# A change to a kernel

A Trainium2 kernel in Tile. Each change is traced through the code before it is run; then its result is given, and at the end why.

## The inputs

From the reference program:

~~~python
D_MODEL = 1024
BATCH = 1
SEQ = 256
DEPTH = 2
CHUNK = 64
Q_BLOCK = 128
EPS = 1e-5
CONV_K = 4
D_MIX = D_MODEL
D_FF = 2816
DA_HEADS = 4
DA_QK = D_MODEL // 32
DA_V = 2 * DA_QK
DA_ROT = DA_QK // 4
ROPE_THETA = 500000.0
M_HEADS = 8
M_HEADDIM = 64
M_INNER = M_HEADS * M_HEADDIM
M_GROUPS = 2
M_STATE = 128
G_HEADS = 4
G_DK = 64
G_DV = 64
ALPHA = (2.0 * DEPTH) ** 0.25
BETA_INIT = (8.0 * DEPTH) ** -0.25
IN_SIZES = (DA_HEADS * 2 * DA_QK, DA_HEADS * 2 * DA_QK, DA_HEADS * DA_V,
            M_INNER, M_INNER + 2 * M_GROUPS * M_STATE, M_HEADS,
            G_HEADS * G_DK, G_HEADS * G_DK, G_HEADS * G_DV, G_HEADS * G_DV, G_HEADS, G_HEADS)
D_IN = sum(IN_SIZES)
IN_SPLITS = tuple(int(s) for s in np.cumsum(IN_SIZES)[:-1])
kernel_name = 'chunk_causal_hybrid_head_groups'
_drawn_inputs = setup_inputs
def setup_inputs(seed: int = 0) -> dict:
    key = jax.random.key(seed)
    ks = iter(jax.random.split(key, 40))
    f32 = jnp.float32
    L = DEPTH
    def nrm(shape, scale):
        return jax.random.normal(next(ks), shape, f32) * scale
    def gain(shape):
        return 1.0 + nrm(shape, 0.02)
    def dt_bias_init(shape):
        u = jax.random.uniform(next(ks), shape, f32, minval=math.log(1e-3), maxval=math.log(1e-1))
        dt = jnp.exp(u)
        return dt + jnp.log(-jnp.expm1(-dt))
    def a_log_init(shape):
        return jnp.log(jax.random.uniform(next(ks), shape, f32, minval=1.0, maxval=16.0))
    return {
        'x': jax.random.normal(next(ks), (BATCH, SEQ, D_MODEL), f32),
        'ffn1_w_gu': nrm((L, D_MODEL, 2 * D_FF), D_MODEL ** -0.5),
        'ffn1_w_down': nrm((L, D_FF, D_MODEL), D_FF ** -0.5 * BETA_INIT),
        'ln1_g': gain((L, D_MODEL)),
        'ln1_b': nrm((L, D_MODEL), 0.02),
        'w_in': nrm((L, D_MODEL, D_IN), D_MODEL ** -0.5),
        'da_lambda': nrm((L, 4, DA_QK), 0.1),
        'da_subln_w': gain((L, DA_V)),
        'm_conv_w': nrm((L, CONV_K, M_INNER + 2 * M_GROUPS * M_STATE), CONV_K ** -0.5),
        'm_conv_b': nrm((L, M_INNER + 2 * M_GROUPS * M_STATE), 0.02),
        'm_dt_bias': dt_bias_init((L, M_HEADS)),
        'm_A_log': a_log_init((L, M_HEADS)),
        'm_D': gain((L, M_HEADS)),
        'm_norm_w': gain((L, M_INNER)),
        'g_conv_w': nrm((L, CONV_K, 2 * G_HEADS * G_DK + G_HEADS * G_DV), CONV_K ** -0.5),
        'g_A_log': a_log_init((L, G_HEADS)),
        'g_dt_bias': dt_bias_init((L, G_HEADS)),
        'g_norm_w': gain((L, G_DV)),
        'w_out': nrm((L, D_MIX, D_MODEL), D_MIX ** -0.5 * BETA_INIT),
        'ln2_g': gain((L, D_MODEL)),
        'ln2_b': nrm((L, D_MODEL), 0.02),
        'ffn2_w_gu': nrm((L, D_MODEL, 2 * D_FF), D_MODEL ** -0.5),
        'ffn2_w_down': nrm((L, D_FF, D_MODEL), D_FF ** -0.5 * BETA_INIT),
        'ln3_g': gain((L, D_MODEL)),
        'ln3_b': nrm((L, D_MODEL), 0.02),
    }
def setup_inputs(seed=0):
    import zlib
    import numpy as np
    out = dict(_drawn_inputs(seed))
    spreads = {}
    factors = {'da_lambda': 5.69,
     'da_subln_w': 8.0,
     'm_conv_b': 5.442,
     'm_D': 8.0,
     'm_norm_w': 7.591,
     'g_A_log': 4.391,
     'g_norm_w': 8.0}
    for name, (base, spread) in spreads.items():
        noise = np.random.default_rng([zlib.crc32(name.encode()), seed]).standard_normal(out[name].shape)
        drawn = base * np.exp(spread * noise) if base else spread * noise
        out[name] = __import__('jax').numpy.asarray(drawn.astype(out[name].dtype))
    for name, factor in factors.items():
        out[name] = (out[name] * factor).astype(out[name].dtype)
    return out
~~~

## The kernel

This version passes the check below. Parts that the changes do not touch are left out, as marked.

~~~python
import math
from contextlib import ExitStack
import numpy as np
import concourse.bass as bass
import concourse.tile as tile
from concourse import mybir
from concourse._compat import with_exitstack
F32 = mybir.dt.float32
F32R = mybir.dt.float32r
AF = mybir.ActivationFunctionType
ALU = mybir.AluOpType
AX = mybir.AxisListType
PE = mybir.EngineType.PE
P = 128
SEQ = 256
D = 1024
DFF = 2816
L = 2
KD = D // P
NCH = DFF // 256
EPS = 1e-5
ALPHA = (2.0 * L) ** 0.25
CONV_K = 4
SP = 2
NBIG, NHALF, NH, NS = 15, 7, 7, 36
LAG = 5
TSC = 2
SLOW = 0.9
PACE = {}
WORD = (0, 1, 6, 7, 2, 3, 4, 5)
NW = LAG + 2
NRAW = 5
C_ID, C_UT, C_SL, C_M1, C_LV = 0, 128, 256, 384, 512
LEVELS = (2, 4, 8, 16, 32)
C_COS = C_LV + 64 * len(LEVELS)
C_SEL = C_COS + 2 * 16
C_N = C_SEL + 2
WIN = (
    ("dqk", ((0, 512),), None),
    ("gd", ((512, 256), (3336, 8), (2304, 8)), None),
    ("qk0", ((2568, 128), (2312, 128)), (0, 128)),
    ("qk1", ((2696, 128), (2440, 128)), (0, 128)),
    ("v", ((2824, 256),), (0, 128)),
    ("m00", ((1280, 256),), (0, 128)),
    ("m01", ((1536, 256),), (0, 128)),
    ("m10", ((1792, 256),), (0, 128)),
    ("m11", ((2048, 256),), (0, 128)),
    ("mz", ((768, 512),), None),
    ("gz", ((3080, 256),), None),
)
def lambda_init(layer):
    return 0.8 - 0.6 * math.exp(-0.3 * layer)
def constants():
    c = np.zeros((P, C_N), np.float32)
    i = np.arange(P)
    c[:, C_ID : C_ID + P] = np.eye(P)
    c[:, C_UT : C_UT + P] = i[:, None] <= i[None, :]
    c[:, C_SL : C_SL + P] = i[:, None] > i[None, :]
    c[:, C_M1 : C_M1 + P] = -1.0 * ((i[:, None] + 1 == i[None, :]) & (i[:, None] % 2 == 0))
    for n, s in enumerate(LEVELS):
        cols = i[(i // s) % 2 == 0]
        rows = ((i // s) % 2 == 1)[:, None] & (i[:, None] // (2 * s) == cols[None, :] // (2 * s))
        c[:, C_LV + 64 * n : C_LV + 64 * (n + 1)] = rows
    freq = np.float32(500000.0) ** (-np.arange(0, 8, 2, dtype=np.float32) / np.float32(8))
    ang = np.arange(SEQ, dtype=np.float32)[:, None] * freq[None, :]
    cos, sin = np.cos(ang), np.sin(ang)
    for b in range(2):
        r = slice(b * P, (b + 1) * P)
        at = C_COS + 16 * b
        c[:, at : at + 16] = np.concatenate([cos[r], cos[r], -sin[r], sin[r]], 1)
    c[:, C_SEL : C_SEL + 2] = i[:, None] // 64 == np.arange(2)[None, :]
    return c
class Kernel:
    def __init__(self, ctx, tc, a, out):
        self.tc, self.nc, self.a, self.out = tc, tc.nc, a, out
        pool = lambda name, bufs, **kw: ctx.enter_context(tc.tile_pool(name=name, bufs=bufs, **kw))
        self.const = pool("const", 1)
        self.raw_p = pool("raw", NRAW)
        self.wh_p = pool("wh", NW)
        self.wl_p = pool("wl", NW)
        self.xt_p = pool("xt", 4)
        self.big_p = pool("big", NBIG)
        self.w_p = pool("w", NHALF)
        self.h_p = pool("h", NH)
        self.s_p = pool("s", NS)
        self.gb_p = pool("gb", 1)
        psum = dict(space=bass.MemoryType.PSUM)
        self.ps_p = pool("ps", 4, **psum)
        self.aux_p = pool("aux", 4, **psum)
        self.n = 0
    def name(self, s):
        self.n += 1
        return f"{s}_{self.n}"
    def big(self, shape, name, dt=F32):
        assert int(np.prod(shape)) <= 1024
        return self.big_p.tile([P, *shape], dt, tag="big", name=self.name(name))
    def w(self, shape, name, dt=F32):
        assert int(np.prod(shape)) <= 512
        return self.w_p.tile([P, *shape], dt, tag="w", name=self.name(name))
    def h(self, b, shape, name, dt=F32):
        assert int(np.prod(shape)) <= 256
        return self.h_p.tile([P, *shape], dt, tag="h", name=self.name(name))
    def s(self, b, n, name):
        assert n <= 48
        t = self.s_p.tile([P, 48], F32, tag="s", name=self.name(name))
        return t[:, :n]
    def aux(self, b, name):
        return self.aux_p.tile([P, 512], F32, tag="aux", name=self.name(name))
    def ps(self, name):
        return self.ps_p.tile([P, 512], F32, tag="ps", name=self.name(name))
    def setup(self):
        nc, a = self.nc, self.a
        c = self.const
        self.x = [c.tile([P, D], F32, name=f"x{b}") for b in range(2)]
        cst = c.tile([P, C_N], F32, name="cst")
        nc.sync.dma_start(cst[:, 0:P], a["cst"][:, 0:P])
        self.load_x(0)
        self.cst = cst
        self.ident = cst[:, C_ID : C_ID + P]
        self.UT = cst[:, C_UT : C_UT + P]
        self.SL = cst[:, C_SL : C_SL + P]
        self.M1 = cst[:, C_M1 : C_M1 + P]
        self.sel = cst[:, C_SEL : C_SEL + 2]
        self.neghalf = c.tile([P, 16], F32, name="neghalf")
        nc.gpsimd.memset(self.neghalf, -0.5)
    def load_x(self, b):
        for n in range(2):
            s = slice(n * 512, (n + 1) * 512)
            self.nc.sync.dma_start(self.x[b][:, s], self.a["x"][0, b * P : (b + 1) * P, s])
    def setup_late(self):
        nc, a = self.nc, self.a
        c = self.const
        nc.sync.dma_start(self.cst[:, P:], a["cst"][:, P:])
        yield 2
        def bc(name, n, *aps):
            t = c.tile([P, n], F32, name=name)
            at = 0
            for ap in aps:
                nc.sync.dma_start(t[:, at : at + ap.shape[0]], ap.partition_broadcast(P))
                at += ap.shape[0]
            return t
        self.bias12, self.nA, self.mD, self.mnw, self.gnw, self.subw, self.nlam = ([] for _ in range(7))
        rows = c.tile([P, P], F32, name="convrows")
        for l in range(L):
            r0 = 64 * l
            nc.sync.dma_start(rows[r0 : r0 + 32], a["m_conv_w"][l].rearrange("k (t c) -> (k t) c", c=P))
            nc.sync.dma_start(rows[r0 + 32 : r0 + 40], a["m_conv_b"][l].rearrange("(t c) -> t c", c=P))
            nc.sync.dma_start(rows[r0 + 40 : r0 + 64], a["g_conv_w"][l].rearrange("k (t c) -> (k t) c", c=P))
            yield 2
            self.bias12.append(bc(f"bias12_{l}", 12, a["g_dt_bias"][l], a["m_dt_bias"][l]))
# ... lines 151 to 160 left out
        ps = self.aux(0, "cwps")
        nc.tensor.transpose(ps[:, :P], rows, self.ident)
        self.cw = c.tile([P, P], F32, name="cw")
        nc.vector.tensor_copy(self.cw, ps[:, :P])
        for l in range(L):
# ... lines 166 to 169 left out
            for m in range(2):
                q = self.h(0, [32], "lq")
                nc.vector.tensor_mul(q, lp[:, l, 2 * m, :], lp[:, l, 2 * m + 1, :])
                nc.vector.tensor_reduce(pr[:, m : m + 1], q, axis=AX.X, op=ALU.add)
            e = self.s(0, 2, "lexp")
            nc.scalar.activation(e, pr, AF.Exp)
            lam = c.tile([P, 1], F32, name=f"lam_{l}")
            nc.vector.tensor_sub(lam, e[:, 0:1], e[:, 1:2])
            nc.vector.tensor_scalar(lam, lam, lambda_init(l), None, op0=ALU.add)
            self.nlam.append(lam)
    def mm3(self, ps, xh, xl, ws, start, stop):
        mm = self.nc.tensor.matmul
        for p, (wh, wl) in zip(ps, ws):
            mm(p, lhsT=xh, rhs=wh, start=start, stop=False)
            mm(p, lhsT=xh, rhs=wl, start=False, stop=False)
            if stop:
                mm(p, lhsT=xl, rhs=wh, start=False, stop=True)
            self.clock += 3 * wh.free_size() / 2400
        if not stop:
            for p, (wh, wl) in zip(ps, ws):
                mm(p, lhsT=xl, rhs=wh, start=False, stop=False)
    def split_from(self, src, hi, lo):
        self.nc.scalar.copy(hi, src)
        self.nc.vector.tensor_tensor(lo, src, hi.bitcast(F32), op=ALU.subtract)
    def transposes(self, srcs, ps):
        for n, t in enumerate(srcs):
            self.nc.tensor.transpose(ps[:, n * P : (n + 1) * P], t, self.ident)
            self.clock += 0.107
    def load(self, u):
        nc = self.nc
        raw = self.raw_p.tile([P, 1024], F32, tag="raw", name=self.name("raw"))
        if u["kind"] in ("gu", "win"):
# ... lines 202 to 204 left out
            k0 = u["part"] * ks * P
            for c0, n in u["cols"]:
                nc.sync.dma_start(
                    t[:, :, at : at + n], u["w"][k0 : k0 + ks * P, c0 : c0 + n].rearrange("(k p) n -> p k n", p=P)
                )
                at += n
            u["n"] = ks * width
        else:
            nc.sync.dma_start(raw, u["w"][u["k"] * P : (u["k"] + 1) * P, :])
            u["n"] = 1024
        u["raw"] = raw
    def split(self, u):
        raw, n = u["raw"], u["n"]
        wh = self.wh_p.tile([P, 1024], F32R, tag="wh", name=self.name("wh"))
        wl = self.wl_p.tile([P, 1024], F32R, tag="wl", name=self.name("wl"))
        for i in range(SP):
            h = slice(i * n // SP, (i + 1) * n // SP)
            self.split_from(raw[:, h], wh[:, h], wl[:, h])
        u["wh"], u["wl"] = wh, wl
    def ready(self, u, b):
        if u["kind"] in ("gu", "win"):
            n = u["part"] * u["ks"] // 4
            return all((u["seg"], n, i) in self.xready for i in ((0, 1) if u["both"] else (b,)))
        return (u["k"] // 2, b) in (self.hT if u["kind"] == "down" else self.mT)
    def job(self, u, b):
        wh, wl = u["wh"], u["wl"]
        if u["kind"] in ("gu", "win"):
            width, ks = u["width"], u["ks"]
            g = u["group"]
            if u["part"] == 0:
                g["ps", b] = [self.ps("ps") for _ in range(len(u["tiles"]) // 2 if u["both"] else 1)]
            banks = g["ps", b]
            last = u["part"] == KD // ks - 1
            if u["both"]:
                for i, c0 in enumerate(u["tiles"]):
                    o = banks[i // 2][:, 256 * (i % 2) : 256 * (i % 2) + 256]
                    for kk in range(ks):
                        k = u["part"] * ks + kk
                        xh, xl = (t[:, :, k % 4, :] for t in self.xT[k // 4])
                        s = slice(kk * width + c0, kk * width + c0 + P)
                        end = last and kk == ks - 1
                        for n, (a, x) in enumerate(((wh[:, s], xh), (wh[:, s], xl), (wl[:, s], xh))):
# ... lines 247 to 250 left out
                        self.clock += 3 * 256 / 2400
                    if i < len(u["tiles"]) - 1:
                        self.step()
                if last:
                    self.spawn(u["then"](u, *banks))
                return
            ps = banks[0][:, :width]
            for kk in range(ks):
                k = u["part"] * ks + kk
                xh, xl = (t[:, b, k % 4, :] for t in self.xT[k // 4])
                s = slice(kk * width, (kk + 1) * width)
                self.mm3([ps], xh, xl, [(wh[:, s], wl[:, s])], k == 0, k == KD - 1)
            if last:
                self.spawn(u["then"](u, b, ps))
        else:
            if u["first"]:
                self.po[b] = [self.ps("po") for _ in range(2)]
            parts = self.hT if u["kind"] == "down" else self.mT
            t, kk = parts[u["k"] // 2, b], u["k"] % 2
            ws = [(wh[:, n * 512 : (n + 1) * 512], wl[:, n * 512 : (n + 1) * 512]) for n in range(2)]
# ... lines 271 to 276 left out
    def spawn(self, chain):
        self.chains.append([self.clock, chain, 0])
        self.go(self.chains[-1])
        self.chains = [c for c in self.chains if c[0] is not None]
    def go(self, c):
        rest = next(c[1], None)
        pace = PACE.get(c[1].__name__, (SLOW,))
        c[0] = None if rest is None else self.clock + pace[min(c[2], len(pace) - 1)] * rest
        c[2] += 1
    def step(self):
        for c in list(self.chains):
            if c[0] is not None and c[0] <= self.clock:
                self.go(c)
        self.chains = [c for c in self.chains if c[0] is not None]
    def mm(self, out, lhsT, rhs, start=True, stop=True):
        self.nc.tensor.matmul(out, lhsT=lhsT, rhs=rhs, start=start, stop=stop)
        self.clock += max(0.213, rhs.free_size() * 4 / 2400)
    def load_gb(self, g, bb):
        nc = self.nc
        tg = self.gb_p.tile([P, D], F32, tag="g", name=self.name("g"))
        tb = self.gb_p.tile([P, D], F32, tag="b", name=self.name("b"))
        nc.sync.dma_start(tg, g.partition_broadcast(P))
        nc.sync.dma_start(tb, bb.partition_broadcast(P))
        self.gb = (tg, tb)
    def norm(self, b, po, scale, seg, last):
# ... lines 302 to 319 left out
        if not last:
            yield 5.5
            yield from self.make_xT(b, seg + 1)
    def rsqrt(self, b, ap, mul, add, n):
        nc = self.nc
        t = self.s(b, n, "rs")
        nc.gpsimd.tensor_scalar(t, ap, mul, add, op0=ALU.mult, op1=ALU.add)
        r = self.s(b, n, "rsq")
        nc.gpsimd.tensor_tensor(r, t, self.neghalf[:, :n], op=ALU.pow)
        return r
    def make_xT(self, b, seg):
# ... lines 331 to 333 left out
        for n in range(2):
            ps = self.aux(b, "xps")
            self.transposes([x[:, (4 * n + k) * P : (4 * n + k + 1) * P] for k in range(4)], ps)
            if b == 0:
                self.next_xT.append(
                    [self.xt_p.tile([P, 2, 4, P], F32R, tag="xt", name=self.name(s)) for s in ("xh", "xl")]
# ... lines 340 to 345 left out
    def to_parts(self, t, b, src, name):
        ps = self.aux(b, name + "ps")
        self.transposes([src[:, k * P : (k + 1) * P] for k in range(2)], ps)
        self.split_from(ps[:, : 2 * P].rearrange("p (k t) -> p k t", k=2), t[:, b, 0], t[:, b, 1])
    def both_parts(self, srcs, name):
        ps = self.aux(0, name + "ps")
        self.transposes([src[:, k * P : (k + 1) * P] for src in srcs for k in range(2)], ps)
        t = self.big([2, 2, 2, P], name, F32R)
        ps = ps.rearrange("p (b k t) -> p b k t", b=2, k=2)
        self.split_from(ps, t[:, :, 0], t[:, :, 1])
        return t
# ... lines 357 to 369 left out
    def after_gu2(self, u, *banks):
        nc = self.nc
        tmp = self.big([2, 2, 256], "sghh")
        sg, hh = tmp[:, 0], tmp[:, 1]
        for j, ps in enumerate(banks):
            nc.scalar.activation(sg[:, j], ps[:, 0:256], AF.Silu)
            nc.vector.tensor_mul(hh[:, j], ps[:, 256:512], sg[:, j])
        t = self.big([2, 2, 2, P], "hT", F32R)
        self.split_from(hh.rearrange("p j (b t) -> p b j t", b=2), t[:, :, 0], t[:, :, 1])
        yield 1.0
        for b in range(2):
            self.hT[u["c"], b] = t[:, b]
    def after_win(self, u, *rest):
        return getattr(self, "after_" + u["name"])(u["l"], *rest)
    def until(self, *keys):
        while any(k not in self.mx for k in keys):
            yield 0.3
    def conv(self, l, ps, acc, tiles, kind, name):
        nc = self.nc
        c0 = 64 * l + (0 if kind == "m" else 40)
        nt = 8 if kind == "m" else 6
        x = ps.rearrange("p (i t) -> p i t", i=2)
        col = lambda k, t: self.cw[:, c0 + k * nt + t : c0 + k * nt + t + 1]
        before = self.w([2, 256], name + "tap")
        for i, t in enumerate(tiles):
            if kind == "m":
                bias = self.cw[:, c0 + 32 + t : c0 + 33 + t]
                nc.scalar.activation(acc[:, i], x[:, i], AF.Identity, scale=col(3, t), bias=bias)
            else:
                nc.scalar.activation(acc[:, i], x[:, i], AF.Copy, scale=col(3, t))
            nc.scalar.activation(before[:, i, 1:], x[:, i, 0:255], AF.Copy, scale=col(2, t))
        a = acc[:, :, 1:]
        nc.vector.tensor_add(a, a, before[:, :, 1:])
        for i, t in enumerate(tiles):
            for k in (1, 0):
                d = 3 - k
                nc.vector.scalar_tensor_tensor(
                    acc[:, i, d:], in0=x[:, i, 0 : 256 - d], scalar=col(k, t), in1=acc[:, i, d:],
                    op0=ALU.mult, op1=ALU.add,
                )
        nc.scalar.activation(acc, acc, AF.Silu)
    def after_gd(self, l, b, ps):
        nc = self.nc
        if b == 0:
            self.dv = self.w([2, 256], "dv")
            self.gates = self.s(b, 32, "gates")
        nc.scalar.copy(self.gates[:, 16 * b : 16 * b + 16], ps[:, 256:272])
        nc.scalar.copy(self.dv[:, b], ps[:, 0:256])
        if b == 1:
            self.spawn(self.decays(l, self.gates.rearrange("p (b n) -> p b n", b=2)))
        yield 0.5
        self.mx["dv", b] = True
    def decays(self, l, hv):
        nc = self.nc
        ve = nc.vector
        stt = ve.scalar_tensor_tensor
        two = lambda t: t.rearrange("p (b n) -> p b n", b=2)
        be = self.s(0, 8, "be")
        nc.scalar.activation(two(be), hv[:, :, 0:4], AF.Exp, scale=-1.0)
        u = self.s(0, 24, "u")
        ve.tensor_tensor(two(u), hv[:, :, 4:16], self.bias12[l].unsqueeze(1).to_broadcast([P, 2, 12]), op=ALU.add)
        e = self.s(0, 24, "e")
        nc.scalar.activation(e, u, AF.Abs)
        nc.scalar.activation(e, e, AF.Exp, scale=-1.0)
        ve.tensor_scalar(be, be, 1.0, None, op0=ALU.add)
        beta = self.s(0, 8, "beta")
        ve.reciprocal(beta, be)
        yield 0.5
        d = self.s(0, 24, "d")
        ve.tensor_scalar(d, e, 2.0, None, op0=ALU.add)
        ve.reciprocal(d, d)
        z = self.s(0, 24, "z")
# ... lines 442 to 446 left out
        for k in (15.0, 13.0, 11.0, 9.0, 7.0, 5.0, 3.0):
            stt(q, in0=q, scalar=1.0 / k, in1=z2, op0=ALU.add, op1=ALU.mult)
        stt(q, in0=q, scalar=1.0, in1=z, op0=ALU.add, op1=ALU.mult)
        ve.tensor_scalar(u, u, 0.0, None, op0=ALU.max)
        sp = self.s(0, 24, "sp")
        stt(sp, in0=q, scalar=2.0, in1=u, op0=ALU.mult, op1=ALU.add)
        a12 = self.s(0, 24, "a12")
        ve.tensor_tensor(two(a12), two(sp), self.nA[l].unsqueeze(1).to_broadcast([P, 2, 12]), op=ALU.mult)
        yield 4
        ps = self.aux(0, "csps")
        self.mm(ps[:, 0:24], lhsT=self.UT, rhs=a12)
        self.mm(ps[:, 24:48], lhsT=self.SL, rhs=a12)
        ecs = self.s(0, 48, "ecs")
        nc.scalar.activation(ecs, ps[:, 0:48], AF.Exp)
        self.mx.update(beta=beta, dt=two(sp)[:, :, 4:12], ecs=two(ecs[:, 0:24]), erev=two(ecs[:, 24:48]))
        for n in range(3):
            ex = self.big([2, 4, P], "ex")
            for b in range(2):
                r = self.w([4, P], "ar")
                at = 12 * b + 4 * n
                ve.tensor_tensor(
                    r,
                    a12[:, at : at + 4].unsqueeze(2).to_broadcast([P, 4, P]),
                    self.UT.unsqueeze(1).to_broadcast([P, 4, P]),
                    op=ALU.mult,
                )
                yield 0.7
                pd = self.aux(b, "dps")
                self.mm(pd, lhsT=self.SL, rhs=r.rearrange("p h l -> p (h l)"))
                nc.scalar.activation(ex[:, b].rearrange("p h l -> p (h l)"), pd, AF.Exp)
            yield 0.6
            if n == 0:
                e8 = ex.rearrange("p b h l -> p (b h) l")
                ve.tensor_tensor(e8, e8, self.UT.unsqueeze(1).to_broadcast([P, 8, P]), op=ALU.mult)
            self.mx["E", n] = ex
    def after_v(self, l, ps):
        nc = self.nc
        vT = self.w([2, 256], "vT")
        self.conv(l, ps, vT, (4, 5), "g", "gv")
        yield 4
        pv = self.aux(0, "vtok")
        self.transposes([vT[:, k, b * P : (b + 1) * P] for b in range(2) for k in range(2)], pv)
        v = self.w([8, 64], "gv")
        nc.scalar.copy(v.rearrange("p h d -> p (h d)"), pv)
        yield 0.5
        self.mx["gv"] = v
    def after_qk0(self, l, ps):
        self.qk, self.sq = self.big([4, 256], "qk"), self.big([4, 256], "sq")
        self.conv(l, ps, self.qk[:, 0:2], (2, 0), "g", "gqk")
        self.nc.scalar.activation(self.sq[:, 0:2], self.qk[:, 0:2], AF.Square)
        yield 0
    def after_qk1(self, l, ps):
        self.conv(l, ps, self.qk[:, 2:4], (3, 1), "g", "gqk")
        self.nc.scalar.activation(self.sq[:, 2:4], self.qk[:, 2:4], AF.Square)
        yield 5
        self.spawn(self.delta(l, self.qk, self.sq))
    def delta(self, l, qk, sq):
        nc = self.nc
        ve = nc.vector
        yield from self.until("beta")
        beta = self.mx["beta"]
        blk = lambda b: slice(b * P, (b + 1) * P)
        pss = self.aux(0, "ssps")
        for b in range(2):
            for i in range(4):
                at = 8 * b + 2 * i
                self.mm(pss[:, at : at + 2], lhsT=sq[:, i, blk(b)], rhs=self.sel)
        ss = self.s(0, 16, "ss")
        ve.tensor_scalar(ss, pss[:, 0:16], 1e-6, None, op0=ALU.add)
        r8 = self.s(0, 16, "r8")
        nc.gpsimd.tensor_tensor(r8, ss, self.neghalf, op=ALU.pow)
        yield from self.until(("E", 0))
        ecs, erev, E = self.mx["ecs"], self.mx["erev"], self.mx["E", 0]
        pick = lambda t, a: t.rearrange("p (c a i) -> p c a i", c=4, a=2)[:, :, a, :]
        pair = lambda t: t.rearrange("p (c i) -> p c i", c=4)
        d, nk, rq = self.s(0, 8, "d"), self.s(0, 8, "nk"), self.s(0, 8, "rq")
        ve.tensor_tensor(pair(d), pick(r8, 0), pick(r8, 0), op=ALU.mult)
        ve.tensor_mul(d, d, beta)
        ve.tensor_tensor(pair(nk), pick(r8, 0), pick(ss, 0), op=ALU.mult)
        ve.tensor_scalar(pair(rq), pick(r8, 1), 0.125, None, op0=ALU.mult)
        LA = []
        for b in range(2):
            t = self.big([2, 2, 2, P], "LA")
            pl = [self.aux(b, "laps") for _ in range(2)]
            for j in range(2):
                for p in range(2):
                    o = slice(64 * p, 64 * p + 64)
                    self.mm(
                        pl[p][:, 256 * j : 256 * j + 256],
                        lhsT=qk[o, 2 * j, blk(b)],
                        rhs=qk[o, 2 * j : 2 * j + 2, blk(b)],
                    )
            for p in range(2):
                for j in range(2):
                    hd = 2 * j + p
                    ve.scalar_tensor_tensor(
                        t[:, p, j],
                        in0=pl[p][:, 256 * j : 256 * j + 256].rearrange("p (a t) -> p a t", a=2),
                        scalar=d[:, 4 * b + hd : 4 * b + hd + 1],
                        in1=E[:, b, hd : hd + 1, :].to_broadcast([P, 2, P]),
                        op0=ALU.mult,
                        op1=ALU.mult,
                    )
            LA.append(t)
            yield 0.5
        b4 = lambda t: t.unsqueeze(2).to_broadcast([P, 4, 64])
        x4 = self.h(0, [4, 64], "x4")
        de = self.s(0, 4, "de")
        ve.tensor_mul(de, d[:, 0:4], erev[:, 0, 0:4])
        pk = self.aux(0, "ktok")
        self.transposes([qk[:, 0, 0:P], qk[:, 2, 0:P]], pk)
        ve.tensor_tensor(x4, pk[:, 0:256].rearrange("p (h d) -> p h d", h=4), b4(de), op=ALU.mult)
        TT = yield from self.inverse(LA)
        yield from self.until("gv")
        rhs = self.w([8, 64], "rhs")
        ve.tensor_tensor(rhs, self.mx["gv"], nk.unsqueeze(2).to_broadcast([P, 8, 64]), op=ALU.mult)
        ne = self.s(0, 4, "ne")
        ve.tensor_scalar(ne, ecs[:, 1, 0:4], -1.0, None, op0=ALU.mult)
        go = self.w([8, 64], "go")
        oS = self.h(1, [4, 64], "oS")
        S = self.h(0, [2, 64], "S")
        for b in range(2):
            if b == 1:
                pr = [self.aux(b, "rps") for _ in range(2)]
                for a in range(2):
                    for j in range(2):
                        for p in range(2):
                            o = slice(64 * p, 64 * p + 64)
                            at = 128 * a + 64 * j
                            self.mm(pr[p][:, at : at + 64], lhsT=qk[o, 2 * j + a, blk(1)], rhs=S[o, j, :])
                for p in range(2):
                    for j in range(2):
                        hd = 2 * j + p
                        ve.scalar_tensor_tensor(
                            rhs[:, 4 + hd],
                            in0=pr[p][:, 64 * j : 64 * j + 64],
                            scalar=ne[:, hd : hd + 1],
                            in1=rhs[:, 4 + hd],
                            op0=ALU.mult,
                            op1=ALU.add,
                        )
                for p in range(2):
                    ve.tensor_tensor(
                        oS[:, p::2, :],
                        pr[p][:, 128:256].rearrange("p (j d) -> p j d", j=2),
                        ecs[:, 1, p:4:2].unsqueeze(2).to_broadcast([P, 2, 64]),
                        op=ALU.mult,
                    )
                yield 1.8
            vnew = self.h(b, [4, 64], "vnew")
            pn = self.aux(b, "vnps")
            for hd in range(4):
                self.mm(pn[:, 64 * hd : 64 * hd + 64], lhsT=TT[:, 4 * b + hd, :], rhs=rhs[:, 4 * b + hd, :])
            nc.scalar.copy(vnew.rearrange("p h d -> p (h d)"), pn[:, 0:256])
            yield 0.8
            if b == 0:
                pS = self.aux(b, "sps")
                for hd in range(4):
                    o = slice(64 * (hd % 2), 64 * (hd % 2) + 64)
                    j = hd // 2
                    self.mm(pS[o, 64 * j : 64 * j + 64], lhsT=x4[:, hd, :], rhs=vnew[:, hd, :])
                nc.scalar.copy(S.rearrange("p j d -> p (j d)"), pS[:, 0:P])
            po = self.aux(b, "ops")
            for hd in range(4):
                self.mm(po[:, 64 * hd : 64 * hd + 64], lhsT=LA[b][:, hd % 2, hd // 2, 1, :], rhs=vnew[:, hd, :])
            out = go[:, 4 * b : 4 * b + 4]
            if b == 0:
                nc.scalar.copy(out.rearrange("p h d -> p (h d)"), po[:, 0:256])
                yield 0.5
            else:
                ve.tensor_tensor(out, po[:, 0:256].rearrange("p (h d) -> p h d", h=4), oS, op=ALU.add)
        sq2 = self.w([8, 64], "sq2")
        nc.scalar.activation(sq2, go, AF.Square)
        gs = self.s(0, 8, "gss")
        ve.tensor_reduce(gs, sq2, axis=AX.X, op=ALU.add)
        ve.tensor_mul(gs, gs, rq)
        ve.tensor_mul(gs, gs, rq)
        r = self.rsqrt(0, gs, 1.0 / 64, EPS, 8)
        ve.tensor_mul(r, r, rq)
        yield 3.5
        ve.tensor_tensor(go, go, r.unsqueeze(2).to_broadcast([P, 8, 64]), op=ALU.mult)
        yield from self.until("gw")
        ve.tensor_mul(go, go, self.mx["gw"])
        yield 0.6
        t = self.both_parts([go[:, 4 * b : 4 * b + 4].rearrange("p h d -> p (h d)") for b in range(2)], "mT")
        yield 0.8
        for b in range(2):
            self.mT[3, b] = t[:, b]
    def inverse(self, LA):
        nc = self.nc
        ve = nc.vector
        TT = self.big([8, P], "TT")
        T = self.big([8, P], "T")
        flat = lambda t: t.rearrange("p h t -> p (h t)")
        LT = lambda e: LA[e // 4][:, e % 2, e % 4 // 2, 0, :]
        for b in range(2):
            ve.tensor_tensor(
                TT[:, 4 * b : 4 * b + 4, :].rearrange("p (j q) t -> p q j t", q=2),
                LA[b][:, :, :, 0, :],
                self.M1.unsqueeze(1).unsqueeze(1).to_broadcast([P, 2, 2, P]),
                op=ALU.mult,
            )
        ve.tensor_tensor(TT, TT, self.ident.unsqueeze(1).to_broadcast([P, 8, P]), op=ALU.add)
        lo, hi = slice(0, 64), slice(64, P)
        for n, s in enumerate(LEVELS):
            cols = lambda t, half: t.rearrange("p h (c x s) -> p h c x s", x=2, s=s)[:, :, :, half, :]
            col1 = lambda t, half: t.rearrange("p (c x s) -> p c x s", x=2, s=s)[:, :, half, :]
            view = lambda t: t.rearrange("p (h c s) -> p h c s", h=8, s=s)
            mask = self.cst[:, C_LV + 64 * n : C_LV + 64 * n + 64]
            G = self.big([8, P], "G")
            ve.memset(cols(G, 1), 0.0)
            ve.transpose(out=flat(T), in_=flat(TT))
            yield 4 if n == 0 else 2.3
            pg = self.aux(0, "gps")
            for e in range(8):
                self.mm(pg[:, 64 * e : 64 * e + 64], lhsT=LT(e), rhs=col1(T[:, e, :], 0))
            ve.tensor_tensor(
                cols(G, 0),
                view(pg),
                mask.rearrange("p (c s) -> p c s", s=s).unsqueeze(1).to_broadcast([P, 8, 64 // s, s]),
                op=ALU.mult,
            )
            yield 1.2
            if s == 32:
                pd = self.aux(0, "ups")
                for e in range(8):
                    self.mm(pd[lo, 32 * e : 32 * e + 32], lhsT=TT[lo, e, lo], rhs=G[lo, e, 0:32])
            pu = self.aux(0, "ups")
            for e in range(8):
                self.mm(pu[:, 64 * e : 64 * e + 64], lhsT=G[:, e, :], rhs=col1(TT[:, e, :], 1))
            if s == 32:
                dT = pd[lo, 0:256].rearrange("p (h s) -> p h s", h=8)
                ve.tensor_tensor(T[lo, :, 0:32], T[lo, :, 0:32], dT, op=ALU.subtract)
            ve.tensor_tensor(cols(TT, 1), cols(TT, 1), view(pu), op=ALU.subtract)
        yield 1.5
        pg = self.aux(0, "gps")
        for e in range(8):
            self.mm(pg[hi, 64 * e : 64 * e + 64], lhsT=LT(e)[lo, hi], rhs=T[lo, e, lo])
        G = self.w([8, 64], "G")
        nc.scalar.copy(G[hi].rearrange("p h s -> p (h s)"), pg[hi, :])
        yield 1.2
        pu = self.aux(0, "ups")
        for e in range(8):
            self.mm(pu[lo, 64 * e : 64 * e + 64], lhsT=G[hi, e, :], rhs=TT[hi, e, hi])
        ve.tensor_scalar(TT[lo, :, hi], pu[lo, :].rearrange("p (h s) -> p h s", h=8), -1.0, None, op0=ALU.mult)
        yield 1.2
        return TT
    def after_m00(self, l, ps):
        self.xsT = self.big([4, 256], "xsT")
        self.conv(l, ps, self.xsT[:, 0:2], (0, 1), "m", "mx")
        yield 0
    def after_m01(self, l, ps):
        nc = self.nc
        xsT = self.xsT
        self.conv(l, ps, xsT[:, 2:4], (2, 3), "m", "mx")
        yield 5
        yield from self.until("dt")
        dt, erev = self.mx["dt"], self.mx["erev"]
        b8 = lambda t: t.unsqueeze(2).to_broadcast([P, 8, 64])
        v8 = lambda t: t.rearrange("p (h d) -> p h d", h=8)
        xdt = self.big([2, 8, 64], "xdt")
        dx = self.big([2, 8, 64], "dx")
        for b in range(2):
            pt = self.aux(b, "xsps")
            self.transposes([xsT[:, k, b * P : (b + 1) * P] for k in range(4)], pt)
            nc.vector.tensor_tensor(xdt[:, b], v8(pt), b8(dt[:, b]), op=ALU.mult)
            nc.vector.tensor_tensor(dx[:, b], v8(pt), b8(self.mD[l]), op=ALU.mult)
            yield 1.4
        xdec = self.w([8, 64], "xdec")
        nc.gpsimd.tensor_tensor(xdec, xdt[:, 0], b8(erev[:, 0, 4:12]), op=ALU.mult)
        self.mx.update(xdt=xdt, dx=dx, xdec=xdec)
    def after_m10(self, l, ps):
        self.bc = self.big([4, 256], "bc")
        self.conv(l, ps, self.bc[:, 0:2], (4, 5), "m", "mbc")
        yield 0
    def after_m11(self, l, ps):
        nc = self.nc
        ve = nc.vector
# ... lines 725 to 728 left out
        for g in range(2):
            self.mm(pa[:, 256 * g : 256 * g + 256], lhsT=bc[:, g, 0:P], rhs=bc[:, 2 + g, :])
        pb = self.aux(1, "cbps")
        for g in range(2):
            self.mm(pb[:, P * g : P * g + P], lhsT=bc[:, g, P:256], rhs=bc[:, 2 + g, P:256])
        CB = self.w([2, 2, P], "CB")
        off = self.h(1, [2, P], "CBo")
        mask = self.UT.unsqueeze(1).to_broadcast([P, 2, P])
        pa = pa.rearrange("p (g b t) -> p g b t", g=2, b=2)
        ve.tensor_tensor(CB[:, :, 0], pa[:, :, 0], mask, op=ALU.mult)
        nc.scalar.copy(off, pa[:, :, 1])
        ve.tensor_tensor(CB[:, :, 1], pb[:, 0:256].rearrange("p (g t) -> p g t", g=2), mask, op=ALU.mult)
        yield from self.until(("E", 1), ("E", 2), "xdt", "xdec")
        xdt, dx = self.mx["xdt"], self.mx["dx"]
        M = [self.mx["E", 1 + g] for g in range(2)]
        for g in range(2):
            for b in range(2):
                ve.tensor_tensor(M[g][:, b], M[g][:, b], CB[:, g, b : b + 1].to_broadcast([P, 4, P]), op=ALU.mult)
        yield 2.5
        y = self.big([2, 8, 64], "y")
        for b in range(2):
            py = self.aux(b, "yps")
            for hd in range(8):
                self.mm(py[:, 64 * hd : 64 * hd + 64], lhsT=M[hd // 4][:, b, hd % 4, :], rhs=xdt[:, b, hd, :])
            ve.tensor_tensor(y[:, b], py.rearrange("p (h d) -> p h d", h=8), dx[:, b], op=ALU.add)
            yield 0.5
        pf = self.aux(1, "yfps")
        for g in range(2):
            self.mm(
                pf[:, 256 * g : 256 * g + 256],
                lhsT=off[:, g],
# ... lines 760 to 762 left out
        ve.tensor_tensor(
            t,
            pf.rearrange("p (h d) -> p h d", h=8),
            self.mx["ecs"][:, 1, 4:12].unsqueeze(2).to_broadcast([P, 8, 64]),
            op=ALU.mult,
        )
        ve.tensor_add(y[:, 1], y[:, 1], t)
        self.mx["y"] = y
    def after_mz(self, l, b, ps):
        nc = self.nc
        ve = nc.vector
        if b == 0:
            self.sz = self.big([2, 512], "sz")
        sz = self.sz
        nc.scalar.activation(sz[:, b], ps, AF.Silu)
        if b == 0:
            return
        yield 0.3
        yield from self.until("y")
        y = self.mx["y"].rearrange("p b h d -> p b (h d)")
        ss = self.s(b, 4, "mss")
# ... lines 784 to 792 left out
        for g in range(2):
            s = slice(256 * g, 256 * g + 256)
            for i in range(2):
                at = 2 * i + g
# ... lines 797 to 806 left out
    def after_dqk(self, l, b, ps):
        nc = self.nc
        ve = nc.vector
        qk = self.w([16, 32], "dqk")
        nc.scalar.copy(qk.rearrange("p g d -> p (g d)"), ps)
        tab = self.cst[:, C_COS + 16 * b : C_COS + 16 * b + 16]
        bc = lambda t: t.unsqueeze(1).to_broadcast([P, 16, t.shape[-1]])
        c1 = self.h(b, [16, 8], "rc")
        ve.tensor_tensor(c1, qk[:, :, 0:8], bc(tab[:, 0:8]), op=ALU.mult)
# ... lines 816 to 819 left out
        yield 3
        flat = qk.rearrange("p g d -> p (g d)")
        pt = self.aux(b, "dtps")
        self.transposes([flat[:, k * P : (k + 1) * P] for k in range(4)], pt)
        qT = self.h(b, [2, P], "dqT")
        nc.scalar.activation(qT.rearrange("p k t -> p (k t)"), pt[:, 0:256], AF.Copy, scale=32.0**-0.5)
        if b == 0:
            self.dkT = self.w([2, 2, P], "dkT")
        kT = self.dkT
        nc.scalar.copy(kT[:, b], pt[:, 256:512].rearrange("p (j t) -> p j t", j=2))
        nk = P * (b + 1)
        nmax = self.s(b, 8, "nmax")
        sums = self.s(b, 8, "sums")
        sm = []
        for i0 in (0, 2):
            yield 1.0
            pis = [self.aux(b, "scps") for _ in range(2)]
            for j in range(2):
                for i in range(2):
                    o = slice(32 * (i0 + i), 32 * (i0 + i) + 32)
                    self.mm(pis[i][:, j * nk : (j + 1) * nk], lhsT=qT[o, j, :], rhs=kT[o, 0 : b + 1, j, :])
            t2 = self.big([2, 2, nk], "sm")
            for i in range(2):
                p3 = pis[i][:, 0 : 2 * nk].rearrange("p (j k) -> p j k", j=2)
# ... lines 844 to 858 left out
        for hd in range(4):
# ... lines 860 to 891 left out
        ve.tensor_reduce(ss, sq, axis=AX.X, op=ALU.add)
# ... lines 893 to 898 left out
        ve.tensor_tensor(o, o, r.unsqueeze(2).to_broadcast([P, 4, 64]), op=ALU.mult)
        ve.tensor_tensor(o, o, self.subw[l].unsqueeze(1).to_broadcast([P, 4, 64]), op=ALU.mult)
# ... lines 901 to 906 left out
    def after_gz(self, l, b, ps):
        nc = self.nc
        if b == 0:
            self.gw = self.w([8, 64], "gw")
        gw = self.gw
        nc.scalar.activation(gw[:, 4 * b : 4 * b + 4].rearrange("p h d -> p (h d)"), ps, AF.Silu)
        if b == 1:
            nc.gpsimd.tensor_tensor(gw, gw, self.gnw[l].unsqueeze(1).to_broadcast([P, 8, 64]), op=ALU.mult)
            yield 1.0
            self.mx["gw"] = gw
# ... lines 917 to 965 left out
    def order(self, units):
# ... lines 967 to 970 left out
        out = []
        def phase(lo, hi, lag):
            at = [lo, lo]
            while at[1] < hi:
                b = 1 if at[0] == hi else int(at[0] - at[1] >= lag(at, hi))
                out.append((b, at[b], at[0] - at[1]))
                at[b] += 1
# ... lines 978 to 994 left out
        def prepare():
            if count["split"] < count["load"] and count["split"] - count["done"] < self.ahead:
                self.split(units[count["split"]])
                count["split"] += 1
            while count["load"] < len(units) and count["load"] - count["split"] < NRAW:
                self.load(units[count["load"]])
                count["load"] += 1
        def products(u, b):
            while not ("wh" in u and self.ready(u, b)):
                prepare()
                if self.chains:
                    self.clock = max(self.clock, min(c[0] for c in self.chains))
                    self.step()
            self.job(u, b)
            if b != 0:
                count["done"] += 1
            prepare()
            self.step()
# ... lines 1013 to 1030 left out
def hybrid_kernel(ctx: ExitStack, tc: tile.TileContext, args: dict, out: bass.AP):
    Kernel(ctx, tc, args, out).run()
_INS = [
# ... lines 1034 to 1037 left out
def build(nc, inputs):
    arrays, args = {}, {}
    given = {name: np.ascontiguousarray(inputs[name]) for name in _INS}
    given["cst"] = constants()
    for name, a in given.items():
        arrays[f"in_{name}_dram"] = a
        args[name] = nc.dram_tensor(f"in_{name}_dram", a.shape, mybir.dt.from_np(a.dtype), kind="ExternalInput").ap()
    out = nc.dram_tensor("out_0_dram", (1, SEQ, D), F32, kind="ExternalOutput").ap()
    with tile.TileContext(nc) as tc:
        hybrid_kernel(tc, args, out)
    return arrays
def kernel(**inputs):
    import concourse.bacc as bacc
    from concourse.bass_utils import run_bass_kernel_spmd
    nc = bacc.Bacc("TRN2", target_bir_lowering=False, num_devices=1)
    arrays = build(nc, inputs)
    r = run_bass_kernel_spmd(nc, [arrays], core_ids=[0])
    return r.results[0]["out_0_dram"]
~~~

## The check

Each version is built for the chip and then run in the instruction-level simulator with its race detector on. The run must end, and the outputs must be finite and agree with the reference within bounds. A version can fail by a data race, a semaphore race, a deadlock, NaN or inf, wrong values, a read of memory that it has not written, or a refusal by the build. The simulator fills memory that was never written with NaN and refuses most reads of bytes that still belong to an earlier tile. Tile gives a tile its slot at its first write; tiles of one tag take their slots in the order in which the code first writes them, while other ready work may be reordered; a deadlock over slots is found when the kernel is built.

## Change 1, to the kernel above

~~~diff
--- before.py
+++ after.py
@@ -22,17 +22,17 @@
 ALPHA = (2.0 * L) ** 0.25
 CONV_K = 4
 SP = 2
-NBIG, NHALF, NH, NS = 15, 7, 7, 36
+NBIG, NHALF, NH, NS = 14, 10, 6, 36
 LAG = 5
 TSC = 2
 SLOW = 0.9
 PACE = {}
-WORD = (0, 1, 6, 7, 2, 3, 4, 5)
+WORD = (0, 1, 2, 3, 4, 5, 6, 7)
 NW = LAG + 2
 NRAW = 5
-C_ID, C_UT, C_SL, C_M1, C_LV = 0, 128, 256, 384, 512
+C_ID, C_UT, C_SL, C_M1, C_I64, C_LV = 0, 128, 256, 384, 448, 512
 LEVELS = (2, 4, 8, 16, 32)
-C_COS = C_LV + 64 * len(LEVELS)
+C_COS = C_LV + 32 * len(LEVELS)
 C_SEL = C_COS + 2 * 16
 C_N = C_SEL + 2
 WIN = (
@@ -56,11 +56,12 @@
     c[:, C_ID : C_ID + P] = np.eye(P)
     c[:, C_UT : C_UT + P] = i[:, None] <= i[None, :]
     c[:, C_SL : C_SL + P] = i[:, None] > i[None, :]
-    c[:, C_M1 : C_M1 + P] = -1.0 * ((i[:, None] + 1 == i[None, :]) & (i[:, None] % 2 == 0))
+    r, q = i[:, None] % 64, np.arange(64)[None, :]
+    c[:, C_M1 : C_M1 + 64] = -1.0 * ((r + 1 == q) & (r % 2 == 0))
+    c[:, C_I64 : C_I64 + 64] = r == q
     for n, s in enumerate(LEVELS):
-        cols = i[(i // s) % 2 == 0]
-        rows = ((i // s) % 2 == 1)[:, None] & (i[:, None] // (2 * s) == cols[None, :] // (2 * s))
-        c[:, C_LV + 64 * n : C_LV + 64 * (n + 1)] = rows
+        cols = q[:, (q[0] // s) % 2 == 0]
+        c[:, C_LV + 32 * n : C_LV + 32 * (n + 1)] = ((r // s) % 2 == 1) & (r // (2 * s) == cols // (2 * s))
     freq = np.float32(500000.0) ** (-np.arange(0, 8, 2, dtype=np.float32) / np.float32(8))
     ang = np.arange(SEQ, dtype=np.float32)[:, None] * freq[None, :]
     cos, sin = np.cos(ang), np.sin(ang)
@@ -119,7 +120,8 @@
         self.ident = cst[:, C_ID : C_ID + P]
         self.UT = cst[:, C_UT : C_UT + P]
         self.SL = cst[:, C_SL : C_SL + P]
-        self.M1 = cst[:, C_M1 : C_M1 + P]
+        self.M1 = cst[:, C_M1 : C_M1 + 64]
+        self.ident64 = cst[:, C_I64 : C_I64 + 64]
         self.sel = cst[:, C_SEL : C_SEL + 2]
         self.neghalf = c.tile([P, 16], F32, name="neghalf")
         nc.gpsimd.memset(self.neghalf, -0.5)
@@ -556,7 +558,8 @@
         pk = self.aux(0, "ktok")
         self.transposes([qk[:, 0, 0:P], qk[:, 2, 0:P]], pk)
         ve.tensor_tensor(x4, pk[:, 0:256].rearrange("p (h d) -> p h d", h=4), b4(de), op=ALU.mult)
-        TT = yield from self.inverse(LA)
+        TT, X = yield from self.inverse(LA)
+        lo, hi = slice(0, 64), slice(64, P)
         yield from self.until("gv")
         rhs = self.w([8, 64], "rhs")
         ve.tensor_tensor(rhs, self.mx["gv"], nk.unsqueeze(2).to_broadcast([P, 8, 64]), op=ALU.mult)
@@ -596,7 +599,9 @@
             vnew = self.h(b, [4, 64], "vnew")
             pn = self.aux(b, "vnps")
             for hd in range(4):
-                self.mm(pn[:, 64 * hd : 64 * hd + 64], lhsT=TT[:, 4 * b + hd, :], rhs=rhs[:, 4 * b + hd, :])
+                e, c = 4 * b + hd, slice(64 * hd, 64 * hd + 64)
+                self.mm(pn[lo, c], lhsT=TT[lo, e, :], rhs=rhs[lo, e, :])
+                self.mm(pn[hi, c], lhsT=X[:, e, :], rhs=rhs[:, e, :])
             nc.scalar.copy(vnew.rearrange("p h d -> p (h d)"), pn[:, 0:256])
             yield 0.8
             if b == 0:
@@ -635,62 +640,65 @@
     def inverse(self, LA):
         nc = self.nc
         ve = nc.vector
-        TT = self.big([8, P], "TT")
-        T = self.big([8, P], "T")
+        TT = self.w([8, 64], "TT")
+        T = self.w([8, 64], "T")
         flat = lambda t: t.rearrange("p h t -> p (h t)")
         LT = lambda e: LA[e // 4][:, e % 2, e % 4 // 2, 0, :]
+        lo, hi = slice(0, 64), slice(64, P)
         for b in range(2):
-            ve.tensor_tensor(
-                TT[:, 4 * b : 4 * b + 4, :].rearrange("p (j q) t -> p q j t", q=2),
-                LA[b][:, :, :, 0, :],
-                self.M1.unsqueeze(1).unsqueeze(1).to_broadcast([P, 2, 2, P]),
-                op=ALU.mult,
-            )
-        ve.tensor_tensor(TT, TT, self.ident.unsqueeze(1).to_broadcast([P, 8, P]), op=ALU.add)
-        lo, hi = slice(0, 64), slice(64, P)
+            for o in (lo, hi):
+                ve.tensor_tensor(
+                    TT[o, 4 * b : 4 * b + 4, :].rearrange("p (j q) t -> p q j t", q=2),
+                    LA[b][o, :, :, 0, o],
+                    self.M1[o].unsqueeze(1).unsqueeze(1).to_broadcast([64, 2, 2, 64]),
+                    op=ALU.mult,
+                )
+        ve.tensor_tensor(TT, TT, self.ident64.unsqueeze(1).to_broadcast([P, 8, 64]), op=ALU.add)
         for n, s in enumerate(LEVELS):
             cols = lambda t, half: t.rearrange("p h (c x s) -> p h c x s", x=2, s=s)[:, :, :, half, :]
             col1 = lambda t, half: t.rearrange("p (c x s) -> p c x s", x=2, s=s)[:, :, half, :]
             view = lambda t: t.rearrange("p (h c s) -> p h c s", h=8, s=s)
-            mask = self.cst[:, C_LV + 64 * n : C_LV + 64 * n + 64]
-            G = self.big([8, P], "G")
+            mask = self.cst[:, C_LV + 32 * n : C_LV + 32 * n + 32]
+            G = self.w([8, 64], "G")
             ve.memset(cols(G, 1), 0.0)
             ve.transpose(out=flat(T), in_=flat(TT))
-            yield 4 if n == 0 else 2.3
+            yield 4 if n == 0 else 1.5
             pg = self.aux(0, "gps")
             for e in range(8):
-                self.mm(pg[:, 64 * e : 64 * e + 64], lhsT=LT(e), rhs=col1(T[:, e, :], 0))
+                for o in (lo, hi):
+                    self.mm(pg[o, 32 * e : 32 * e + 32], lhsT=LT(e)[o, o], rhs=col1(T[o, e, :], 0))
             ve.tensor_tensor(
                 cols(G, 0),
-                view(pg),
-                mask.rearrange("p (c s) -> p c s", s=s).unsqueeze(1).to_broadcast([P, 8, 64 // s, s]),
+                view(pg[:, 0:256]),
+                mask.rearrange("p (c s) -> p c s", s=s).unsqueeze(1).to_broadcast([P, 8, 32 // s, s]),
                 op=ALU.mult,
             )
-            yield 1.2
-            if s == 32:
-                pd = self.aux(0, "ups")
-                for e in range(8):
-                    self.mm(pd[lo, 32 * e : 32 * e + 32], lhsT=TT[lo, e, lo], rhs=G[lo, e, 0:32])
+            yield 0.8
             pu = self.aux(0, "ups")
             for e in range(8):
-                self.mm(pu[:, 64 * e : 64 * e + 64], lhsT=G[:, e, :], rhs=col1(TT[:, e, :], 1))
+                for o in (lo, hi):
+                    self.mm(pu[o, 32 * e : 32 * e + 32], lhsT=G[o, e, :], rhs=col1(TT[o, e, :], 1))
             if s == 32:
-                dT = pd[lo, 0:256].rearrange("p (h s) -> p h s", h=8)
+                for e in range(8):
+                    self.mm(pu[lo, 256 + 32 * e : 288 + 32 * e], lhsT=TT[lo, e, :], rhs=G[lo, e, 0:32])
+                dT = pu[lo, 256:512].rearrange("p (h s) -> p h s", h=8)
                 ve.tensor_tensor(T[lo, :, 0:32], T[lo, :, 0:32], dT, op=ALU.subtract)
-            ve.tensor_tensor(cols(TT, 1), cols(TT, 1), view(pu), op=ALU.subtract)
-        yield 1.5
+            ve.tensor_tensor(cols(TT, 1), cols(TT, 1), view(pu[:, 0:256]), op=ALU.subtract)
+        X = self.w([8, 64], "X")
+        nc.scalar.copy(flat(X[hi]), flat(TT[hi]))
+        yield 1.2
         pg = self.aux(0, "gps")
         for e in range(8):
-            self.mm(pg[hi, 64 * e : 64 * e + 64], lhsT=LT(e)[lo, hi], rhs=T[lo, e, lo])
+            self.mm(pg[hi, 64 * e : 64 * e + 64], lhsT=LT(e)[lo, hi], rhs=T[lo, e, :])
         G = self.w([8, 64], "G")
         nc.scalar.copy(G[hi].rearrange("p h s -> p (h s)"), pg[hi, :])
-        yield 1.2
+        yield 0.8
         pu = self.aux(0, "ups")
         for e in range(8):
-            self.mm(pu[lo, 64 * e : 64 * e + 64], lhsT=G[hi, e, :], rhs=TT[hi, e, hi])
-        ve.tensor_scalar(TT[lo, :, hi], pu[lo, :].rearrange("p (h s) -> p h s", h=8), -1.0, None, op0=ALU.mult)
-        yield 1.2
-        return TT
+            self.mm(pu[lo, 64 * e : 64 * e + 64], lhsT=G[hi, e, :], rhs=TT[hi, e, :])
+        ve.tensor_scalar(X[lo], pu[lo, :].rearrange("p (h s) -> p h s", h=8), -1.0, None, op0=ALU.mult)
+        yield 0.8
+        return TT, X
     def after_m00(self, l, ps):
         self.xsT = self.big([4, 256], "xsT")
         self.conv(l, ps, self.xsT[:, 0:2], (0, 1), "m", "mx")
~~~

### Trace

1. Hunks in order.
- Pool counts: tag big 15→14, tag w 7→10, tag h 7→6.
- `WORD` reordered; changes unit and chain timing only.
- Constants: `M1` becomes [128,64], new `C_I64` at 448, level masks 32 columns wide, `C_COS` moves.
- `setup`: `M1` view narrowed, `ident64` added.
- `delta`: takes `TT, X`; the `pn` product splits into a lo and a hi matmul in one aux bank.
- `inverse`: `TT`, `T`, `G` move from big [8,128] to w [8,64]; `pg`, `pu` are written by lo and hi matmuls; `pd` merges into `pu[lo, 256:512]`; new tile `X` (tag w).

2. Constants. `M1` is 384..447, `I64` 448..511, levels 512..671, `C_COS` = 672, `C_SEL` = 704, `C_N` = 706. No overlap. `cols = q[:, mask]` has shape (1,32), so the mask is [128,32]. For s=2, partition 66: r=2, r//2 odd, r//4=0, so columns 0,1 are set, the right block. `cst[:, P:]` is loaded whole in `setup_late`, covering `ident64`.

3. Space per partition. Big loses 4096 B, w gains 3×2048 = 6144 B, h loses 1024 B, `cst` drops from 866 to 706 columns, −640 B. Net +384 B. The left-out lines keep the total from being formed; the growth is small.

4. Initial `TT`. `LA[b][o, :, :, 0, o]` and `M1[o]` and the output all start at the same partition, 0 or 64, so both SBUF inputs share a quadrant. Four calls cover all partitions and heads before the `ident64` add reads `TT`. The head order `(j q)` matches `LT(e)`: e%2 = p, e%4//2 = j.

5. Level arithmetic. `ve.transpose` on [128,512] flips 32×32 blocks in place. For s ≤ 16 only blocks on the diagonal of each half matter; partition 64+r, column c holds element (64+r, 64+c), diagonal blocks land on themselves. For s=32, `col1(T,0)` is columns 0:32. Rows 0:32 hold T11; rows 32:64 hold the transpose of `TT[32:64, 0:32]`, which is zero. The mask keeps rows 32:64: G = L21·T11. `pu` rows 0:32 = G^T·T22^T, rows 32:64 zero since `cols(G,1)` was memset. `T[lo, :, 32:64]` rows 0:32 come from `TT[0:32, 32:64]`, still zero at that transpose. `dT` = T22·G fills T21. The algebra holds.

6. Final stage and `X`. `X[hi]` is copied from `TT[hi]` after the last subtract; `X[lo]` is written from `pu[lo]`. Both precede the read in `delta`. `pn[hi] = X^T·rhs` over 128 rows gives T21·rhs_lo + T22·rhs_hi; `pn[lo]` gives T11·rhs_lo. Both halves of columns 0:256 are written before the copy. `G[hi]` is the only part of the last `G` read. No unwritten read here.

7. Written-bits in the merged `pu`. In `inverse`, `self.mm` uses start=True and stop=True on every call, so each overwrites and nothing accumulates. The start flag clears bits, not data, so `pu[:, 0:256]` survives the later writes at 256:512. Values stay intact.

8. PSUM bank sharing in `pg`. Each aux tile is [128,512] fp32, 2048 B, one bank. Trip e=0: o=lo has `lhsT=LT(0)[0:64, 0:64]`, row tile 0, output partitions 0:64, columns 0:32. o=hi has operands at partition 64, row tile 64, output partitions 64:128, columns 0:32 of the same bank. Trip e=3 repeats at columns 96:128, e=7 at 224:256. Sixteen back-to-back matmuls alternate row tiles into one bank with no data dependence between them. Are they ordered enough? The Trainium skill, "PSUM — Partial Sum Buffer", quotes the vendor's tiling guide: different row tiles may not access the same bank at once, and software has to synchronise them. Tile gives two TensorE instructions queue order only, which does not suffice across row tiles; each row tile needs a PSUM tile of its own. The Trainium skill, "TensorE: Matmul & The Clock Gate", states that matmuls in distinct row groups run concurrently, starting a few ns apart. So lo and hi are in flight together in one bank.

9. Does the quadrant split close it? The lo write covers quadrants 0-1, the hi write quadrants 2-3. The collision measured for two row tiles was in one bank and one quadrant, and engines in different quadrants ran clean. The quoted vendor rule, however, allows disjoint partitions of a bank only for different column tiles and forbids the bank outright for different row tiles; here both tile coordinates differ, (0,0) against (64,64). The kernel's own layout follows the stricter rule: `pl`, `pr` and `pis` are lists of two aux tiles indexed by the row tile. `pS[o, ...]` shares a bank only with full-row operands, a pure column split. The old `pd` (row tile lo, 64 rows) was kept apart from `pu` (128 rows). No line in the new loop adds a wait or a second bank, so the suspicion stays open: certain under the bank rule, absent under the quadrant rule.

10. The same pattern elsewhere. `pu` alternates lo and hi likewise, and at s=32 the last hi matmul is followed by lo matmuls at columns 256:288 onward, different quadrants again. `pn` pairs a 64-row tile at (0,0) with a 128-row matmul writing partitions 64:128; the two share array rows 0:64 and write disjoint quadrants. The last two loops use one row tile per bank (`pg[hi]` from lo rows, `pu[lo]` from hi rows) and are clean.

11. Slots. Tag w now holds `TT` and `T` through `inverse`, one `G` per level, then `X`, `rhs`, `go`, `sq2`. Long-lived neighbours: `dv`, `gv`, `dkT`, `xdec`, `CB`, `gw`, plus short ones (`tap`, `vT`, `ar`, `dqk`). Peak from `delta` is about 4 (`TT`, `X`, `rhs`, `go`), two more than before against three added slots. Big loses `TT`, `T`, `G` and one slot. Tag h at 6: `delta` holds `x4`, `oS`, `S`, `vnew`; `off`, `qT`, `rc` come from other chains. With `WORD` changed the overlap depends on `segments`, `order` and `run`, which are left out; a slot deadlock is possible and not shown by the printed lines.

12. Weighing. Values, constants and first reads check out in steps 2 to 7. A slot deadlock or lack of space would be met first, at build, yet both are only possible. The sharing of one bank by two row tiles occurs on every schedule, first in `pg` at level s=2 of layer 0, and nothing orders the pair beyond the queue. The doubt is whether disjoint quadrants count as a conflict; should they not, the version likely passes. The forecast is a PSUM bank conflict between the lo and hi matmuls.

Verdict before the run: it fails with a data race (chance of passing: 40 in 100).

### Result

The version passed the check. It also gave the right result on a Trainium2 chip.

## Why change 1 passed

A near version failed with a data race:

~~~text
PsumBankConflict: PSUM bank conflict (core 0): PE WRITE(vnps_550_3643) and the earlier PE WRITE(vnps_550_3643) both use PSUM bank 4, partitions 64-95, and nothing orders them: the earlier instruction is PE instruction #2071 and engine PE is only synchronized with PE instructions through #2051. PSUM collision: two Tensor Engine matmuls from different row tiles (stationary operands at SBUF partitions 64 and 0, tiling mode 64x64) write the same PSUM bank quadrant (partitions 64-127 and 64-127) without ordering. The PE array runs different row tiles of one tiling mode concurrently; on trn2 this is NRT error 1004 (PSUM_COLLISION) at 4 or more fp32 columns per matmul and silently wrong sums at 1-2 [cut]
~~~

From that version to this one:

~~~diff
--- before.py
+++ after.py
@@ -602,6 +602,5 @@
                 e, c = 4 * b + hd, slice(64 * hd, 64 * hd + 64)
                 self.mm(pn[lo, c], lhsT=TT[lo, e, :], rhs=rhs[lo, e, :])
-                self.mm(pn[hi, c], lhsT=TT[hi, e, :], rhs=rhs[hi, e, :], stop=False)
-                self.mm(pn[hi, c], lhsT=X[lo, e, :], rhs=rhs[lo, e, :], start=False)
+                self.mm(pn[hi, c], lhsT=X[:, e, :], rhs=rhs[:, e, :])
             nc.scalar.copy(vnew.rearrange("p h d -> p (h d)"), pn[:, 0:256])
             yield 0.8
@@ -686,4 +685,6 @@
                 ve.tensor_tensor(T[lo, :, 0:32], T[lo, :, 0:32], dT, op=ALU.subtract)
             ve.tensor_tensor(cols(TT, 1), cols(TT, 1), view(pu[:, 0:256]), op=ALU.subtract)
+        X = self.w([8, 64], "X")
+        nc.scalar.copy(flat(X[hi]), flat(TT[hi]))
         yield 1.2
         pg = self.aux(0, "gps")
@@ -696,5 +697,4 @@
         for e in range(8):
             self.mm(pu[lo, 64 * e : 64 * e + 64], lhsT=G[hi, e, :], rhs=TT[hi, e, :])
-        X = self.w([8, 64], "X")
         ve.tensor_scalar(X[lo], pu[lo, :].rearrange("p (h s) -> p h s", h=8), -1.0, None, op0=ALU.mult)
         yield 0.8
~~~

The riskiest place is a PSUM bank written by matmuls from two row tiles. The rule, from the message, is per bank and quadrant: two row tiles of one tiling mode must not write the same quadrant unordered.

The near version broke it in `vnps`. `lhsT=TT[hi, e, :]` (partition 64) and `lhsT=X[lo, e, :]` (partition 0) both wrote `pn[hi, c]`, which matches the message's "partitions 64 and 0" and "64-127 and 64-127".

This version stacks both factors in `X`. `nc.scalar.copy(flat(X[hi]), flat(TT[hi]))` fills the upper half, and the single 128-row `self.mm(pn[hi, c], lhsT=X[:, e, :], rhs=rhs[:, e, :])` is the only writer of partitions 64:128. The `pn[lo, c]` matmul stays on 0:64. In the level loop, `pg[o, ...]` and `pu[o, ...]` slice operands and output with the same `o`, so each row tile keeps its own two quadrants.

The Trainium skill, "PSUM — Partial Sum Buffer", quotes a vendor sentence that denies a whole bank to different row tiles. That is stricter than the message. The page's measured collision was within one bank and quadrant, which agrees with the message. The correct result on the chip supports the quadrant reading for these pairs. A chip run of the near version: not run.

The trace in hindsight. Step 9 went wrong: "The kernel's own layout follows the stricter rule: `pl`, `pr` and `pis` are lists of two aux tiles". It assumed these splits favour the bank rule without checking their output partitions. Their stationary operands (`qk[o, 2 * j, blk(b)]`, `qT[o, j, :]`) have 128 columns, and outputs such as `pl[p][:, ...]` span all four quadrants, so the quadrant rule demands two banks as well. The old `pu` filled all 512 columns of its bank, so the old `pd` needed another bank under either rule. None of this separates the two rules.

Step 8's "each row tile needs a PSUM tile of its own" is too wide for disjoint quadrants. Steps 9 and 10 had already found disjoint quadrants in `pg`, `pu` and `pn`, and step 9 noted that the measured collision was within one quadrant. Step 12 still ranked the vendor sentence above that. The counts in steps 2 and 3 (706 columns, +384 B) are right.

To carry over. When a change splits a matmul into row halves that share one PSUM tile, list each matmul's stationary start partition and output quadrants, and look for two row tiles writing the same quadrant. An existing two-bank split says nothing about bank against quadrant if its outputs cover all 128 partitions.
